# A change to a kernel

A Trainium2 kernel in raw Bass. Each change is traced through the code before it is run; then its result is given, and at the end why.

## The inputs

From the reference program:

~~~python
D_MODEL = 1024
BATCH = 1
SEQ = 256
DEPTH = 1
SSD_HEADS = 16
SSD_HEAD_DIM = 64
SSD_INNER = SSD_HEADS * SSD_HEAD_DIM
SSD_GROUPS = 2
SSD_STATE = 128
SSD_CONV = 4
SSD_CHUNK = 128
CONV_CH = SSD_INNER + 2 * SSD_GROUPS * SSD_STATE
SB_HEADS = 8
SB_HEAD_DIM = 64
SB_INNER = SB_HEADS * SB_HEAD_DIM
SB_BLOCK = 128
N_BRANCH = 2
MEM_LEN = 256
XA_HEADS = 4
XA_HEAD_DIM = 128
XA_INNER = XA_HEADS * XA_HEAD_DIM
N_EXPERTS = 32
TOP_K = 4
D_FF = D_MODEL
SWIGLU_LIMIT = 7.0
SWIGLU_ALPHA = 1.702
MOE_BLOCK = 256
EPS = 1e-6
SPLIT_Z = SSD_INNER
SPLIT_XBC = SPLIT_Z + CONV_CH
SPLIT_DT = SPLIT_XBC + SSD_HEADS
SPLIT_Q = SPLIT_DT + SB_INNER
SPLIT_K = SPLIT_Q + SB_INNER
SPLIT_V = SPLIT_K + SB_INNER
N_IN = SPLIT_V + N_BRANCH * D_MODEL
kernel_name = "hybrid_ssd_stickbreak_moe_block"
~~~

The reference program's inputs, by name, type and shape:

~~~text
x: float32 [1, 256, 1024]
mem: float32 [1, 256, 1024]
g_mix: float32 [1, 1024]
w_in: float32 [1, 1024, 6160]
conv_w: float32 [1, 4, 1536]
conv_b: float32 [1, 1536]
dt_bias: float32 [1, 16]
a_log: float32 [1, 16]
d_skip: float32 [1, 16]
g_ssd: float32 [1, 1024]
w_ssd_out: float32 [1, 1024, 1024]
w_sb_out: float32 [1, 512, 1024]
w_out: float32 [1, 1024, 1024]
g_xattn: float32 [1, 1024]
g_mem: float32 [1, 1024]
w_xq: float32 [1, 1024, 512]
w_xkv: float32 [1, 1024, 1024]
w_xo: float32 [1, 512, 1024]
g_moe: float32 [1, 1024]
w_router: float32 [1, 1024, 32]
b_router: float32 [1, 32]
w_gu: float32 [1, 32, 1024, 2048]
b_gu: float32 [1, 32, 2048]
w_down: float32 [1, 32, 1024, 1024]
b_down: float32 [1, 32, 1024]
g_final: float32 [1024]
~~~

## The kernel

This version passes the check below. Parts that the changes do not touch are left out, as marked.

~~~python
from contextlib import ExitStack
import numpy as np
import concourse.bass as bass
from concourse import mybir
F32 = mybir.dt.float32
F32R = mybir.dt.float32r
BF16 = mybir.dt.bfloat16
U32 = mybir.dt.uint32
I32 = mybir.dt.int32
ALU = mybir.AluOpType
ACT = mybir.ActivationFunctionType
AX = mybir.AxisListType
# ... lines 13 to 24 left out
NE, TOPK, FF = 32, 4, 1024
# ... lines 26 to 44 left out
GU_PR = KD // 2
EXP_PR = GU_PR + FF // P // 4
# ... lines 47 to 65 left out
CHUNKS = [(n, c) for n, st in enumerate(STRIPES) for c in range(st[3] // 4)]
# ... lines 67 to 69 left out
FRONT_CH = len(CHUNKS)
# ... lines 71 to 74 left out
    before = EMPTIED[:EMPTIED.index(n) + 1]
# ... lines 76 to 82 left out
LAST_RAW = FRONT_CH - RING_SPLIT
# ... lines 84 to 96 left out
    return dict(lo_tile(m, k) for k in range(KT))
def lo_count(m):
    return lo_tile(m, KT - 1)
def hi_count(m, k):
    return k + 1 if m == 0 else KT + m
def halves_pair(m):
    return (HALF_SLOT + 2 * (m % SPLIT)) // 2
QUADS = 5
RING_QUADS = RING // 4
KV_QUAD, SPARE_QUAD = RING_QUADS, RING_QUADS + 1
QUAD_ORDER = [KV_QUAD, 0, 1, 2, SPARE_QUAD]
STEP_PR = BODY * EXP_PR
assert (LAST_RAW % RING_SPLIT, RING_SPLIT, X_SLOT) == (2, 5, 5)
assert STEP_PR % OLD_PAIRS == 0
assert PAIRS == 2 * QUADS and halves_pair(FRONT_CH - 3) == 3 and halves_pair(FRONT_CH - 1) == 5
DN_PR = EXP_PR - GU_PR
MAIN_PR = NE * EXP_PR
def gu_at(n, c):
    return c if n == 0 else n * EXP_PR - DN_PR + c
def dn_at(n, c):
    return (n + 1) * EXP_PR - DN_PR + GU_PR + c if n < NE - 1 else MAIN_PR - DN_PR + c
ONCE = PAIRS
GATHERED_IN = {3: (0, 2, 4, 6), **{n: (2 * (n % GE),) for n in range(GE, NE - GE)}}
GATHERS_BY = {n: GE + sum(len(GATHERED_IN.get(i, ())) for i in range(n + 1)) for n in range(NE)}
TURNED_IN = 6
BIASED_IN = (29, 30)
FIN_IN = (28, 29)
EARLY = [(0, 3), (1, 0), (1, 1), (0, 2), (0, 0), (1, 2), (1, 3)]
HALVED = 5 * QUADS
SHIFTED = 2 * HALVED
LAST_WHOLE = MAIN_PR // 2 - 11
def home(m):
    return (m - (ONCE < m < SHIFTED)) % PAIRS
def whole(quad):
    return HALVED <= quad <= LAST_WHOLE
def pair_sem(m):
    return home(m) - home(m) % 2 if whole(m // 2) else home(m)
def pair_filled(m):
    if m == ONCE:
        return 16
    return 16 * sum(i != ONCE and pair_sem(i) == pair_sem(m) and not (whole(i // 2) and i % 2)
                    for i in range(m + 1 if not whole(m // 2) else m - m % 2 + 1))
def last_user(m):
    return max(i for i in range(m - m % 2 if whole(m // 2) else m)
               if i != ONCE and (home(i) == home(m) or whole(m // 2) and home(i) // 2 == home(m) // 2))
TR_X, TR_Y, TR_MEM, TR_MERGED, TR_H1, TR_H2 = range(6)
NORMED = [1, 3, 5]
WARM = (18, 8, 4)
XLO = {TR_MERGED: (2, 4)}
# ... lines 146 to 153 left out
def build(nc, x, mem, g_mix, w_in, conv_w, conv_b, dt_bias, a_log, d_skip, g_ssd, w_ssd_out,
# ... lines 155 to 159 left out
    with ctx:
        def sb(name, shape, dt=F32):
            return ctx.enter_context(nc.sbuf_tensor(name, shape, dt))
        def sem(name):
            return ctx.enter_context(nc.semaphore(name))
# ... lines 165 to 270 left out
        xqT = kT
        hn2 = xn
        prob = xbuf[:, 0:TB * D].rearrange("p (u m) -> p u m", m=T)
        probT = small[:].rearrange("p (h m t) -> p h m t", h=H_XA, m=TB)
        rankx, gatex = (junk_t[:, i * TB * TABW:(i + 1) * TB * TABW].rearrange("p (b e) -> p b e", b=TB)
                        for i in range(2))
        bgu = front_tri[:].rearrange("p a b -> p (a b)")
        hn_hi = nc.alloc_sbuf_tensor_at("hn_hi", [P, TB, D], F32R, offset=h_at)
        hn_lo = nc.alloc_sbuf_tensor_at("hn_lo", [P, TB, D], F32R, offset=xn_at)
        back_hi, back_lo = (nc.alloc_sbuf_tensor_at(f"back_{part}", [P, TB, SW], F32R, offset=xbuf_at + i * TB * SW * 4)
                            for i, part in enumerate(("hi", "lo")))
        first_hot = nc.alloc_sbuf_tensor_at("first_hot", [P, TB, GE * SLOTS], F32R, offset=aligned_of["scr"] + 512 * 4)
        bdn = xs[:, 0, 0:SW]
        gfin = xs[:, 1, :]
        xgT = [xs[:].rearrange("p b d -> p (b d)").rearrange("p (k s) -> p k s", k=KD),
               nT]
        gl = xbuf[:, 0:512]
        ul = xbuf[:, 512:1024]
        sg = xbuf[:, 1024:1536]
        actv = xbuf[:, 1536:2048]
        actT = xbuf[:, 2048:2560].rearrange("p (c s) -> p c s", c=8)
        yb = xbuf[:, 2560:3072]
# ... lines 293 to 298 stand in the diff
        oh4 = scr[:, 2, 0:TB * TOPK * NE].rearrange("p (b j e) -> p b j e", b=TB, j=TOPK)
        ohg = xbuf[:, 2048:2048 + TB * TOPK * NE].rearrange("p (b j e) -> p b j e", b=TB, j=TOPK)
        hotT = scr[:, 3, 2 * P:4 * P].rearrange("p (b t) -> p b t", b=TB)
        sel = scr[:, 3, 0:GE * SLOTS].rearrange("p (e s) -> p e s", e=GE)
        def pair_rows(t):
            return t[:].rearrange("p b (c q k) -> p b c k q", q=P, k=4)
        def paired(t):
            return t[:].rearrange("p b (c k q) -> p b c k q", k=4, q=P)
        def ring_slot(m):
            return ring[:, slot(m), :]
        def quad_home(q):
            r = QUAD_ORDER[q]
            return {KV_QUAD: kv_quad, SPARE_QUAD: spare_quad}[r][:, :, :] if r >= RING_QUADS else \
                ring[:, 4 * r:4 * r + 4, :]
        def pair_home(q):
            return quad_home(q // 2)[:, 2 * (q % 2):2 * (q % 2) + 2, :]
        def main_pair(m):
            return once[:, :, :] if m == ONCE else pair_home(home(m))
        def main_full(m):
            return once_in if m == ONCE else pair_full[pair_sem(m)]
        def quadrant(i):
            return slice(NE * i, NE * i + NE)
        ps = ctx.enter_context(nc.psum_tensor("ps", [P, 8, 512], F32))
        x_in, prm_in, dtw_in, mem_in, late_in, moe_in = map(
            sem, ("x_in", "prm_in", "dtw_in", "mem_in", "late_in", "moe_in"))
        fin_done, fin_out = sem("fin_done"), sem("fin_out")
        slot_full = [sem(f"slot_full{i}") for i in range(RING_SPLIT)]
        pair_full = [sem(f"pair_full{i}") for i in range(PAIRS)]
        over_full = [sem(f"over_full{i}") for i in range(OLD_PAIRS)]
        chunk_used = sem("chunk_used")
        consts = sem("consts")
        sq_done = sem("sq_done")
        rstd, mean_sq = sem("rstd"), sem("mean_sq")
        hi_ready, xhi_ready, xlo_ready = sem("hi_ready"), sem("xhi_ready"), sem("xlo_ready")
        lo_ready = {"dve": sem("lo_ready_dve"), "pool": sem("lo_ready_pool")}
        normed, normed_act, sq_dve = sem("normed"), sem("normed_act"), sem("sq_dve")
        tr_done = sem("tr_done")
        x_hi, x_hi_dve, x_lo, y_hi, y_lo, m_hi, m_lo, h_hi, h_lo = map(
            sem, ("x_hi", "x_hi_dve", "x_lo", "y_hi", "y_lo", "m_hi", "m_lo", "h_hi", "h_lo"))
        table_in = sem("table_in")
        pt_done, pcol_ready = sem("pt_done"), sem("pcol_ready")
        tap_out, conv_done, silu_done = sem("tap_out"), sem("conv_done"), sem("silu_done")
        stripe_out = {"act": sem("stripe_out_act"), "dve": sem("stripe_out_dve"), "conv": conv_done}
        dt_hi, dt_lo, dt_chan, dt_taken = map(sem, ("dt_hi", "dt_lo", "dt_chan", "dt_taken"))
        dt_proj, dt_raw, dt_log, a_ready, da_ready, d_lo_ready = map(
            sem, ("dt_proj", "dt_raw", "dt_log", "a_ready", "da_ready", "d_lo_ready"))
        cs_done, cs_exp, cb_done, cbm_ready = map(sem, ("cs_done", "cs_exp", "cb_done", "cbm_ready"))
        xs_tr, xs_out, xdt_ready = sem("xs_tr"), sem("xs_out"), sem("xdt_ready")
        d_ready, seg_done, e_ready, g_ready, ydiag = map(
            sem, ("d_ready", "seg_done", "e_ready", "g_ready", "ydiag"))
        y_taken = sem("y_taken")
        xw_ready, st_done, st_out, yoff_done, yoff_taken = map(
            sem, ("xw_ready", "st_done", "st_out", "yoff_done", "yoff_taken"))
        silu_z, gate_sig, y_full = sem("silu_z"), sem("gate_sig"), sem("y_full")
        sb_lg, sb_log, sb_sp, sb_acc, sb_min, sb_w, sb_wm, sb_o, sb_out = map(
            sem, ("sb_lg", "sb_log", "sb_sp", "sb_acc", "sb_min", "sb_w", "sb_wm", "sb_o", "sb_out"))
        xa_lg, xa_max, xa_exp, xa_prob, xa_tr, xa_trout, xa_o, xa_oout, xa_olo = map(
            sem, ("xa_lg", "xa_max", "xa_exp", "xa_prob", "xa_tr", "xa_trout", "xa_o", "xa_oout", "xa_olo"))
        xq_half, xq_out, xa_trout_dve, xo_half, h2_added, h2_act, h2_dve, wr_ready = map(
            sem, ("xq_half", "xq_out", "xa_trout_dve", "xo_half", "h2_added", "h2_act", "h2_dve", "wr_ready"))
        rt_done, rt_max, rt_exp, rt_mask, rk_done, rk_ready, gt_out = map(
            sem, ("rt_done", "rt_max", "rt_exp", "rt_mask", "rk_done", "rk_ready", "gt_out"))
        hot_ready, gathered, gather_out = sem("hot_ready"), sem("gathered"), sem("gather_out")
        gl_ready, gu_read, sg_ready, act_ready = map(
            sem, ("gl_ready", "gu_read", "sg_ready", "act_ready"))
        ht_done, ht_out, at_done, at_out, yb_ready, comb_done, y_done, yb_last, up_ready, \
            gatehot_made, sel_ready = map(
            sem, ("ht_done", "ht_out", "at_done", "at_out", "yb_ready", "comb_done", "y_done",
                  "yb_last", "up_ready", "gatehot_made",
                  "sel_ready"))
        hot_kept = sem("hot_kept")
        dve_step, act_step = sem("dve_step"), sem("act_step")
        out_sem, out_ready = sem("out_sem"), sem("out_ready")
        tail_full, seeded, bdn_in, once_in = sem("tail_full"), sem("seeded"), sem("bdn_in"), sem("once_in")
        rounded, hn_lo_ready = sem("rounded"), sem("hn_lo_ready")
        block = ctx.enter_context(nc.Block())
        def low_part(eng, ops, name, m, tiles=range(KT)):
            eng.wait_ge(slot_full[slot(m)], filled(m))
            for k in tiles:
                eng.wait_ge(hi_ready, hi_count(m, k))
                c = slice(k * SW, (k + 1) * SW)
                ops.tensor_tensor(w_lo[:, m % SPLIT, c], ring_slot(m)[:, c], w_hi[:, m % SPLIT, c],
                                  ALU.subtract).then_inc(lo_ready[name], 1)
        def overflow_cond(eng):
            eng.wait_ge(rk_ready, 2)
            return eng.value_load(cnt_i[0:1, 0:1], min_val=0, max_val=T) > SLOTS
        @block.sync
        def _(sp_):
            def gate_up_rows(e, quad):
                src = w_gu[0, bass.ds(e, 1), quad * 4 * P:(quad + 1) * 4 * P, :]
                return src.rearrange("e (p k) n -> p (e k) n", p=P)
            def fetch_gate_up(w, e, c, full):
                sp_.dma_start(w, gate_up_rows(e, c // 2)[:, 2 * (c % 2):2 * (c % 2) + 2, :]).then_inc(full, 16)
            def fetch_quad(m, e, c):
                sp_.dma_start(quad_home(m // 2 % QUADS), gate_up_rows(e, c // 2)).then_inc(main_full(m), 16)
            def fetch_down(w, e, c, full, tail=None):
                src = w_down[0, bass.ds(e, 1), :, :].rearrange("e (p k) n -> p (e k) n", p=P)[:, 4 * c:4 * c + 4, :]
                dst = w.rearrange("p a (k n) -> p (a k) n", k=2)
                if tail is None:
                    sp_.dma_start(dst, src).then_inc(full, 16)
                else:
                    sp_.dma_start(dst[:, 0:2, :], src[:, 0:2, :]).then_inc(full, 16)
                    sp_.dma_start(dst[:, 2:4, :], src[:, 2:4, :]).then_inc(tail, 16)
# ... lines 402 to 405 left out
            def first_free(q):
                r, late = QUAD_ORDER[q // 2], q % 2
                if r == 0:
                    eng, count = lo_count(LAST_RAW + 1 if late else FRONT_CH - 1)
                    sp_.wait_ge(lo_ready[eng], count)
                elif r == 1 and not late:
                    eng, count = lo_count(LAST_RAW + 2)
                    sp_.wait_ge(lo_ready[eng], count)
                    sp_.wait_ge(chunk_used, products_done(FIRST["xq"]))
                elif r == KV_QUAD and not late:
                    sp_.wait_ge(xa_lg, H_XA)
                    sp_.wait_ge(chunk_used, products_done(FIRST["xv"]))
# ... lines 418 to 420 left out
                elif r != SPARE_QUAD:
                    sp_.wait_ge(chunk_used, next(m for m in range(FRONT_CH - SPLIT, FRONT_CH)
# ... lines 423 to 430 left out
            for m, (n, c) in enumerate(CHUNKS):
# ... lines 432 to 453 left out
                if m == CHUNK_AT[(FIRST["xk"], 0)]:
                    fetch_down(main_pair(dn_at(0, 0)), 0, 0, main_full(dn_at(0, 0)))
                if m == CHUNK_AT[(FIRST["xk"], 1)]:
                    sp_.wait_ge(sb_o, 4)
                    for i in range(4):
                        sp_.dma_start(bgu[quadrant(i), :], b_gu[0, :, i * SW:(i + 1) * SW]).then_inc(moe_in, 16)
                if m == CHUNK_AT[(FIRST["xv"], 0)]:
                    sp_.wait_ge(chunk_used, products_done(FIRST["sb_out"] + 2))
                    fetch_down(main_pair(dn_at(0, 1)), 0, 1, main_full(dn_at(0, 1)))
# ... lines 463 to 465 left out
            def pair_free(m):
                if m < dn_at(0, 0):
                    first_free(home(m))
                elif m == ONCE:
                    sp_.wait_ge(seeded, TB)
                    sp_.wait_ge(tr_done, 4 * TR_H2 + 4)
                    sp_.wait_ge(rt_done, TB)
                else:
                    sp_.wait_ge(chunk_used, FRONT_CH + last_user(m) + 1)
            for n, c in EARLY:
                m = gu_at(n, c)
                pair_free(m)
                fetch_gate_up(main_pair(m), n, c, main_full(m))
            for n in range(2, NE + 1):
                for c in range(GU_PR):
                    if n < NE:
                        m = gu_at(n, c)
                        if not whole(m // 2):
                            pair_free(m)
                            fetch_gate_up(main_pair(m), n, c, main_full(m))
                        elif c % 2 == 0:
                            pair_free(m)
                            fetch_quad(m, n, c)
                if n == NE - 3:
                    sp_.wait_ge(chunk_used, FRONT_CH + gu_at(NE - GE - 1, GU_PR))
                    for half in range(2):
                        sp_.dma_start(bdn[quadrant(half), :], b_down[0, :, half * SW:(half + 1) * SW]
                                      ).then_inc(bdn_in, 16)
                for c in range(DN_PR):
                    if n >= 2:
                        m = dn_at(n - 1, c)
                        if not whole(m // 2):
                            pair_free(m)
                            fetch_down(main_pair(m), n - 1, c, main_full(m),
                                       tail_full if m == MAIN_PR - 1 else None)
                        elif c == 0:
                            pair_free(m)
                            fetch_down_quad(m, n - 1)
            def overflow_pairs(it, g):
                for j in range(BODY):
                    for c in range(EXP_PR):
                        m = j * EXP_PR + c
                        sp_.wait_ge(chunk_used, it * STEP_PR + (FRONT_CH + MAIN_PR + m - OLD_PAIRS + 1))
                        w, full = pair_home(m % OLD_PAIRS), over_full[m % OLD_PAIRS]
                        if c < GU_PR:
                            fetch_gate_up(w, g * BODY + j, c, full)
                        else:
                            fetch_down(w, g * BODY + j, c - GU_PR, full)
            with sp_.If(overflow_cond(sp_)):
                sp_.wait_ge(chunk_used, FRONT_CH + MAIN_PR)
                with sp_.Fori(0, NPASS - 1) as p_:
                    with sp_.Fori(0, NIT) as g:
# ... lines 518 to 523 left out
        def _(pool):
# ... lines 525 to 541 left out
            for dst, src, pat, cm, op in ((u_incl, ones, 1, -1, ALU.is_ge), (u_strict, ones, 1, -1, ALU.is_gt),
                                          (l_strict, ones, -1, 1, ALU.is_gt), (nl_incl, nones, -1, 1, ALU.is_ge)):
                nc.gpsimd.affine_select(out=dst[:], in_=src[:], compare_op=op, fill=0.0, base=0,
# ... lines 545 to 578 left out
            for m in range(38, FRONT_CH):
# ... lines 580 to 590 left out
        def _(pe):
# ... lines 592 to 614 left out
            def channel_products(n, src, c, b0, tiles):
# ... lines 616 to 632 left out
                i.then_inc(chunk_used, 1)
            def first_products(c, b0, passes):
# ... lines 635 to 651 left out
                i.then_inc(chunk_used, 1)
# ... lines 653 to 666 left out
            def token_products(n, src, c, b0, tiles, blocks=range(TB), middle=None):
# ... lines 668 to 683 left out
                if b == TB - 1:
                    i.then_inc(chunk_used, 1)
# ... lines 686 to 703 left out
            def ones_products(times, bank=2):
                for _ in range(times):
                    mm(ps[:, bank, 0:P], ones[:], ones[:], start=True, stop=True)
# ... lines 707 to 922 left out
            def h_transposes(half, b, bank):
                for k in range(4):
                    i = nc.tensor.transpose(ps[:, bank, k * P:(k + 1) * P], pair_rows(h)[:, b, half, k, :], ident[:])
# ... lines 926 to 961 left out
            pe.wait_ge(moe_in, 64)
            pe.wait_ge(sel_ready, 1)
            bias(0)
            def gather(k0):
                for k in range(2):
                    c = slice((k0 + k) * P, (k0 + k + 1) * P)
                    for b in range(TB):
                        hot = onehot_r[:, b, :, :].rearrange("p e s -> p (e s)")
                        mm(ps[:, 7, k * T:(k + 1) * T], hn_hi[:, b, c], hot, start=(b == 0), stop=False)
                        i = mm(ps[:, 7, k * T:(k + 1) * T], hn_lo[:, b, c], hot, start=False, stop=(b == 1))
                i.then_inc(gathered, 1)
            def first_gather(k0):
# ... lines 974 to 976 left out
                bank = 7 - k0 // 2 % 2
                for k in range(2):
                    for b in range(TB):
                        i = mm(ps[:, bank, k * T:(k + 1) * T], hn2[:, b, (k0 + k) * P:(k0 + k + 1) * P],
                               onehot[:, b, :, :].rearrange("p e s -> p (e s)"), start=(b == 0), stop=(b == 1))
                i.then_inc(gathered, 1)
            def back_gather(k0):
                pe.wait_ge(rounded, 2)
                pe.wait_ge(hn_lo_ready, 1)
                pe.wait_ge(gather_out, k0 // 2 - 1)
                bank = 7 - k0 // 2 % 2
                for k in range(2):
                    c = slice((k0 - 4 + k) * P, (k0 - 3 + k) * P)
                    for b in range(TB):
                        mm(ps[:, bank, k * T:(k + 1) * T], back_hi[:, b, c], first_hot[:, b, :],
                           start=(b == 0), stop=False)
                        i = mm(ps[:, bank, k * T:(k + 1) * T], back_lo[:, b, c], first_hot[:, b, :],
                               start=False, stop=(b == 1))
                i.then_inc(gathered, 1)
            def turn_gates():
                pe.wait_ge(rt_mask, 3)
                mm(ps[:, 6, T:T + NE], ones_b[:], mask[:, 0, :], start=True, stop=False)
                mm(ps[:, 6, T:T + NE], ones_b[:], mask[:, 1, :], start=False, stop=True).then_inc(rk_done, 1)
                for b in range(TB):
                    for half in range(2):
# ... lines 1002 to 1014 stand in the diff
                for half in range(2):
                    mm(ps[:, 2 * b + half, :], gateT[quadrant(half), b, :], bdn[quadrant(half), :],
                       start=False, stop=False, skip_group_check=True)
            def final_gain(half):
                for c in range(4):
                    g = pcol[:, ROW_FIN + 4 * half + c:ROW_FIN + 4 * half + c + 1].broadcast_to([P, P])
                    i = mm(ps[:, 7, c * P:(c + 1) * P], g, ident[:], start=True, stop=True)
                i.then_inc(fin_done, 1)
            def gate_up(j, homes, with_gathers=False, between=None):
                xg = xgT[j // GE]
                for k in range(KD):
                    if with_gathers and k % 2 == 0:
                        pe.wait_ge(gather_out, k // 2 + 1)
                    if k % 2 == 0:
                        full, count, gu = homes(k // 2)
                        pe.wait_ge(full, count)
                    w = gu[:, k % 2, :]
                    for q in range(2):
                        for half in range(2):
                            i = mm(ps[64 * half:64 * half + 64, 4 + q, :],
                                   xg[:, k, (j % GE) * SLOTS:(j % GE + 1) * SLOTS],
                                   w[:, q * FF + half * 512:q * FF + half * 512 + 512],
                                   start=False, stop=(k == KD - 1), skip_group_check=True)
                    if k % 2:
                        i.then_inc(chunk_used, 1)
                    if with_gathers and k == 3:
                        back_gather(4)
                        back_gather(6)
                    if between is not None and k == 3:
                        between()
            def down(homes, tail=False, between=None, turned=actT):
                for k in range(FF // P):
                    if between is not None and k == 4:
                        between()
                    if k % 4 == 0:
                        full, count, w = homes(k // 4)
                        pe.wait_ge(full, count)
                        w = w.rearrange("p a (k n) -> p (a k) n", k=2)
                    if tail and k == FF // P - 2:
                        pe.wait_ge(tail_full, 16)
                    for half in range(2):
                        i = mm(ps[64 * half:64 * half + 64, 6, :], turned[:, k, :],
                               w[:, k % 4, half * 512:(half + 1) * 512],
                               start=(k == 0), stop=(k == FF // P - 1), skip_group_check=True)
                    if k % 4 == 3:
                        i.then_inc(chunk_used, 1)
            def main_home(m):
                return main_full(m), pair_filled(m), main_pair(m)
            def turn_hot(j, bank=6):
                for b in range(TB):
                    i = nc.tensor.transpose(ps[:, bank, b * P:(b + 1) * P],
                                            gatehot[:, b, j % GE].rearrange("p u s -> p (u s)"), ident[:])
                i.then_inc(ht_done, 1)
            def turn_act():
                for c in range(8):
                    for half in range(2):
                        r = slice(64 * half, 64 * half + 64)
                        i = mm(ps[r, 7, c * 64:(c + 1) * 64], actv[r, c * 64:(c + 1) * 64], ident[r, r],
                               start=True, stop=True)
                i.then_inc(at_done, 1)
            def turn_first():
                pe.wait_ge(act_ready, 1)
                turn_act()
                turn_hot(0)
            for n in range(NE):
                if n == 0:
                    first_gather(0)
# ... lines 1082 to 1084 left out
                gate_up(n % BODY, lambda c, n=n: main_home(gu_at(n, c)), with_gathers=n == 0,
                        between=turn_first if n == 1 else None)
# ... lines 1087 to 1091 left out
                ks = GATHERED_IN.get(n, ())
                if n == GE - 1 or ks and n % GE == 0:
                    pe.wait_ge(hot_ready, n // GE + 2)
                if n == GE - 1:
                    pe.wait_ge(hn_lo_ready, 2)
                if ks:
                    gather(ks[0])
                pe.wait_ge(ht_out, n)
                def second_gather():
                    pe.wait_ge(gather_out, GATHERS_BY[n - 1] + 1)
                    gather(ks[1])
                def turn_last():
                    pe.wait_ge(gu_read, NE)
                    pe.wait_ge(act_ready, NE)
                    turn_act()
                    turn_hot(NE - 1, 4)
                down(lambda c, n=n: main_home(dn_at(n - 1, c)),
                     between=turn_last if n == NE - 1 else second_gather if len(ks) > 1 else None)
                if len(ks) > 2:
                    pe.wait_ge(gather_out, GATHERS_BY[n - 1] + 2)
                    gather(ks[2])
                if n in FIN_IN:
                    final_gain(n - FIN_IN[0])
                if n in BIASED_IN:
                    pe.wait_ge(bdn_in, 32)
                    down_bias(n - BIASED_IN[0])
                if n < NE - 1:
                    if n % GE == GE - 1:
                        pe.wait_ge(sel_ready, n // GE + 2)
                    pe.wait_ge(gu_read, n + 1)
# ... lines 1122 to 1131 stand in the diff
                if n == TURNED_IN:
                    turn_gates()
                if ks:
                    pe.wait_ge(gather_out, GATHERS_BY[n])
                if n in FIN_IN:
                    pe.wait_ge(fin_out, n - FIN_IN[0] + 1)
                pe.wait_ge(act_ready, n + 1)
                turn_act()
                if n == TURNED_IN:
                    pe.wait_ge(gt_out, 1)
                    pe.wait_ge(rk_ready, 1)
                turn_hot(n)
# ... lines 1144 to 1149 stand in the diff
                            it * (16 * STEP_PR // OLD_PAIRS) + 16 * (m // OLD_PAIRS + 1), pair_home(m % OLD_PAIRS))
                for j in range(BODY):
                    n = it * BODY + (NE + j)
                    if j % GE == 0:
                        pe.wait_ge(gather_out, n + GE)
                    gate_up(j, lambda c: over_home(j * EXP_PR + c))
                    if j % GE == 0:
                        pe.wait_ge(hot_ready, it * 2 + (NIT * 2 + j // GE + 2))
                    gather(2 * (j % GE))
                    pe.wait_ge(yb_ready, n + 1)
                    combine()
                    pe.wait_ge(gather_out, n + (GE + 1))
                    pe.wait_ge(act_ready, n + 1)
                    turn_hot(j)
                    turn_act()
                    if j % GE == GE - 1:
                        pe.wait_ge(sel_ready, it * 2 + (NIT * 2 + j // GE + 2))
                    pe.wait_ge(gu_read, n + 1)
                    bias((j + 1) % GE)
                    pe.wait_ge(ht_out, n + 1)
                    pe.wait_ge(at_out, n + 1)
                    down(lambda c: over_home(j * EXP_PR + GU_PR + c))
            with pe.If(overflow_cond(pe)):
                pe.wait_ge(hot_kept, 1)
                pe.wait_ge(hot_ready, NE // GE + 1)
                for j in range(GE):
                    if j:
                        pe.wait_ge(gather_out, NE + j)
                    gather(2 * j)
                pe.wait_ge(sel_ready, NIT * 2 + 1)
                pe.wait_ge(gu_read, NE)
                bias(0)
                with pe.Fori(0, NPASS - 1) as p_:
                    with pe.Fori(0, NIT) as g:
                        overflow_experts(p_ * NIT + g)
                pe.wait_ge(gather_out, NPASS * NE + GE)
                pe.wait_ge(at_out, NPASS * NE)
                final_gain(0)
                pe.wait_ge(fin_out, 3)
# ... lines 1189 to 1195 stand in the diff
            count = [0]
            def step(ins):
                count[0] += 1
                ins.then_inc(act_step, 1)
                act.wait_ge(act_step, count[0])
            sq = [0]
            def squares(src, c0):
                if sq[0]:
                    act.wait_ge(sq_done, sq[0])
                sq[0] += 1
                af(junk[:, 0:src.shape[1]], src, ACT.Square, accum_out=ss[:, c0:c0 + 1]).then_inc(sq_done, 1)
            split = [0]
            def splits_to(last):
                for m in range(split[0], min(last + 1, FRONT_CH)):
                    if m >= SPLIT:
                        act.wait_ge(chunk_used, m - SPLIT + 1)
                    act.wait_ge(slot_full[slot(m)], filled(m))
                    af(w_hi[:, m % SPLIT, :], ring_slot(m), ACT.Copy).then_inc(hi_ready, 1)
                    split[0] = m + 1
            def normalise(dst, src, c0, rstds):
                act.wait_ge(rstd, rstds)
                af(dst[:, 0], src[:, 0], ACT.Copy, scale=ss[:, c0:c0 + 1]).then_inc(normed_act, 1)
            def empty(n, func=ACT.Copy, scale=1.0, ahead=True):
# ... lines 1219 to 1221 left out
                act.wait_ge(chunk_used, products_done(n))
# ... lines 1223 to 1225 left out
                if layout == "channel":
                    src = src.rearrange("p b (c t) -> p (b c) t", t=T)
                    dst = {"q": qT, "k": kT, "xk": xkT, "xq": xqT}[name][:, 0:4, :]
                else:
                    dst = {"v": lambda: v[:, :, :], "xv": lambda: xv,
                           "z": lambda: z[:, :, i * SW:(i + 1) * SW],
                           "gate": lambda: gates[:, :, i * SW:(i + 1) * SW]}[name]()
                return af(dst, src, func, scale=scale).then_inc(stripe_out["act"], 1)
# ... lines 1234 to 1261 left out
            for n in range(3):
                splits_to(products_done(n) + SPLIT - 2)
                act.wait_ge(chunk_used, products_done(n))
# ... lines 1265 to 1399 left out
            act.wait_ge(chunk_used, products_done(n))
# ... lines 1401 to 1416 left out
            def h2_copy(half, b, bank, nth):
                act.wait_ge(tr_done, 4 * TR_H2 + nth)
                af(nT[:, 4 * half:4 * half + 4, b * P:(b + 1) * P], ps[:, bank, :].rearrange("p (k t) -> p k t", k=4),
# ... lines 1420 to 1432 left out
            for b in range(TB):
                af(ps[:, 2 * b:2 * b + 2, :].rearrange("p a d -> p (a d)"), h[:, b], ACT.Copy).then_inc(seeded, 1)
# ... lines 1435 to 1445 left out
            def take_hot(n, dst=hotT, bank=6):
                act.wait_ge(ht_done, n + 1)
                af(dst.rearrange("p b t -> p (b t)"), ps[:, bank, 0:2 * P], ACT.Copy).then_inc(ht_out, 1)
            def take_act(n, dst=actT):
                act.wait_ge(at_done, n + 1)
                af(dst.rearrange("p c s -> p (c s)"), ps[:, 7, :], ACT.Copy).then_inc(at_out, 1)
# ... lines 1452 to 1455 left out
            for n in range(NE):
# ... lines 1457 to 1459 left out
                if n == 2:
                    act.wait_ge(chunk_used, FRONT_CH + ONCE + 1)
# ... lines 1462 to 1469 left out
                else:
                    take_act(n, actT_last)
                    take_hot(n, hotT_last, 4)
            with act.If(overflow_cond(act)):
                act.wait_ge(comb_done, NE - 1)
                act.wait_ge(ht_out, NE)
                af(hotT, hotT_last, ACT.Copy).then_inc(hot_kept, 1)
# ... lines 1477 to 1483 left out
                act.wait_ge(chunk_used, FRONT_CH + NPASS * NE * EXP_PR)
                act.wait_ge(ht_out, NPASS * NE)
                af(hotT_last, hotT, ACT.Copy).then_inc(hot_kept, 1)
                take_gain(2)
                take_gain(3)
            for b in range(TB):
                act.wait_ge(y_done, b + 1)
                squares(ps[:, 2 * b:2 * b + 2, :].rearrange("p a d -> p (a d)"), 12 + b)
        @block.vector
        def _(dve):
# ... lines 1494 to 1499 left out
            def squares(dst, src, c0):
                V.tensor_tensor_reduce(out=dst[:, 1, :], in0=src[:, 1, :], in1=src[:, 1, :], scale=1.0, scalar=0.0,
                                       op0=ALU.mult, op1=ALU.add,
                                       accum_out=ss[:, c0 + 1:c0 + 2]).then_inc(sq_dve, 1)
            def normalise(dst, src, c0, blocks=(1,)):
                for b in blocks:
                    V.tensor_scalar(dst[:, b], src[:, b], ss[:, c0 + b:c0 + b + 1], None,
# ... lines 1507 to 1699 left out
            for n in range(2):
                c = slice(n * SW, (n + 1) * SW)
                s = FIRST["ssd_out"] + 2 * n
                dve.wait_ge(chunk_used, products_done(s))
# ... lines 1704 to 1707 left out
                dve.wait_ge(chunk_used, products_done(s))
# ... lines 1709 to 1719 left out
            def add_stripe(name, n):
                s = FIRST[name] + n
                hc = h[:, :, n * SW:(n + 1) * SW]
                dve.wait_ge(chunk_used, products_done(s))
# ... lines 1724 to 1758 left out
            def h2_copy(half, b, bank, nth):
                dve.wait_ge(tr_done, 4 * TR_H2 + nth)
                V.tensor_copy(nT[:, 4 * half:4 * half + 4, b * P:(b + 1) * P],
                              ps[:, bank, :].rearrange("p (k t) -> p k t", k=4)).then_inc(h2_dve, 1)
# ... lines 1763 to 1769 left out
            dve.wait_ge(chunk_used, products_done(n))
# ... lines 1771 to 1794 left out
            def next_onehot(col, ins_sem, dst=onehot_r):
                for b in range(TB):
                    i = V.tensor_tensor(dst[:, b], iota_b,
# ... lines 1798 to 1801 left out
            def take_gathered(buf, k0, bank=7):
                g = gmoe[:, k0:k0 + 2].unsqueeze(2).broadcast_to([P, 2, T])
                V.tensor_tensor(buf[:, k0:k0 + 2, :], ps[:, bank, :].rearrange("p (k s) -> p k s", k=2), g,
# ... lines 1805 to 1824 left out
            V.memset(yb, 0.0).then_inc(yb_ready, 1)
            first_taken(4)
            first_taken(6)
            def selections(gr, n, hot=onehot_r):
                dve.wait_ge(hot_ready, gr + 1)
                for b in range(TB):
                    i = V.tensor_tensor(gatehot[:, b],
                                        hot[:, b].unsqueeze(2).broadcast_to([P, GE, 2, SLOTS]),
                                        gatex[:, b, bass.ds(gr * GE, GE)].unsqueeze(2).unsqueeze(2)
                                        .broadcast_to([P, GE, 2, SLOTS]), ALU.mult)
                i.then_inc(gatehot_made, 1)
                dve.wait_ge(gathered, n + GE)
                dve.wait_ge(gatehot_made, gr + 1)
                next_onehot(gr * GE + GE, hot_ready)
            def activations(n, used):
                dve.wait_ge(chunk_used, used)
                V.tensor_scalar(gl, ps[:, 4, :], LIM, None, ALU.min).then_inc(gl_ready, 1)
                V.tensor_scalar(ul, ps[:, 5, :], LIM, -LIM, ALU.min, ALU.max).then_inc(gu_read, 1)
                dve.wait_ge(gl_ready, n + 1)
                dve.wait_ge(gu_read, n + 1)
                V.scalar_tensor_tensor(out=ul, in0=ul, scalar=1.0, in1=gl, op0=ALU.add,
                                       op1=ALU.mult).then_inc(up_ready, 1)
                dve.wait_ge(up_ready, n + 1)
# ... lines 1848 to 1858 stand in the diff
                        dve.wait_ge(ht_done, n)
                    selections(n // GE, n, onehot if n == 0 else onehot_r)
                activations(n, FRONT_CH + gu_at(n, GU_PR))
                for i, k0 in enumerate(GATHERED_IN.get(n, ())[:3]):
                    dve.wait_ge(gathered, GATHERS_BY[n - 1] + i + 1)
                    take_gathered(xgT[1 - n // GE % 2], k0)
                if n % GE == GE - 1:
                    next_sel(n + 1)
                if n > 0:
                    take_down(FRONT_CH + dn_at(n - 1, DN_PR), n - 1 if n > 1 else None).then_inc(yb_ready, 1)
                for k0 in GATHERED_IN.get(n, ())[3:]:
                    dve.wait_ge(gathered, GATHERS_BY[n])
                    take_gathered(xgT[1 - n // GE % 2], k0)
                if n == TURNED_IN:
                    dve.wait_ge(gt_out, 1)
                    V.tensor_reduce(cnt_f[:], ps[:, 6, T:T + NE], AX.X, ALU.max).then_inc(rk_ready, 1)
                    dve.wait_ge(rk_ready, 1)
                    V.tensor_copy(cnt_i[:], cnt_f[:]).then_inc(rk_ready, 1)
            def overflow_experts(it):
                for j in range(BODY):
                    n = it * BODY + (NE + j)
                    take_down(it * STEP_PR + (FRONT_CH + MAIN_PR + j * EXP_PR), n - 1).then_inc(yb_ready, 1)
                    if j % GE == 0:
                        selections(it * 2 + (NIT * 2 + j // GE), n)
                    activations(n, it * STEP_PR + (FRONT_CH + MAIN_PR + j * EXP_PR + GU_PR))
                    dve.wait_ge(gathered, n + GE + 1)
                    take_gathered(xgT[1 - j // GE], 2 * (j % GE))
                    if j % GE == GE - 1:
                        next_sel((it * 2 + (NIT * 2 + j // GE + 1)) * GE)
            with dve.If(overflow_cond(dve)):
                dve.wait_ge(fin_out, 2)
                dve.wait_ge(hot_kept, 1)
                for j in range(GE):
                    dve.wait_ge(gathered, NE + j + 1)
                    take_gathered(xgT[0], 2 * j)
                with dve.Fori(0, NPASS - 1) as p_:
                    with dve.Fori(0, NIT) as g:
                        overflow_experts(p_ * NIT + g)
# ... lines 1897 to 1903 stand in the diff
                dve.wait_ge(rstd, 7 + b)
                V.scalar_tensor_tensor(out=xn[:, b, :], in0=whole[b], scalar=ss[:, 12 + b:13 + b], in1=gfin,
                                       op0=ALU.mult, op1=ALU.mult).then_inc(out_ready, 1)
_INS = ["x", "mem", "g_mix", "w_in", "conv_w", "conv_b", "dt_bias", "a_log", "d_skip", "g_ssd", "w_ssd_out",
        "w_sb_out", "w_out", "g_xattn", "g_mem", "w_xq", "w_xkv", "w_xo", "g_moe", "w_router", "b_router",
        "w_gu", "b_gu", "w_down", "b_down", "g_final"]
def kernel(**inputs):
    import concourse.bacc as bacc
    from concourse.bass_utils import run_bass_kernel_spmd
    nc = bacc.Bacc("TRN2", target_bir_lowering=False, num_devices=1, dynamic_dma_scratch_size=1024)
    arrays, args = {}, []
    for name in _INS:
        a = np.ascontiguousarray(inputs[name])
        arrays[f"in_{name}"] = a
        args.append(nc.dram_tensor(f"in_{name}", a.shape, mybir.dt.from_np(a.dtype), kind="ExternalInput").ap())
    args.append(nc.dram_tensor("out_h", (1, T, D), F32, kind="ExternalOutput").ap())
    build(nc, *args)
    r = run_bass_kernel_spmd(nc, [arrays], core_ids=[0])
    return r.results[0]["out_h"]
~~~

## The check

Each version is built for the chip and then run in the instruction-level simulator with its race detector on. The run must end, and the outputs must be finite and agree with the reference within bounds. A version can fail by a data race, a semaphore race, a deadlock, NaN or inf, wrong values, a read of memory that it has not written, or a refusal by the build. The simulator fills memory that was never written with NaN and refuses most reads of bytes that still belong to an earlier tile. The race detector takes semaphore waits and drains, with what follows from them, as order. Queue order serves between TensorE's matmuls and transposes, except in the row-tile case below; on another engine it does not order a compute instruction's write after an earlier compute instruction's read, whatever the distance. It also counts as data races, when nothing orders them, two engines on one PSUM bank and 32-partition quadrant, reads included; two matmuls from different row tiles of one tiling mode into one bank and quadrant; and two Pool instructions in which different Q7 cores both read or both write the same 16 partitions, the cores being counted from each operand's start partition. A wait on an engine's compute instruction covers its earlier compute instructions. Most reads of SBUF or PSUM bytes last written under another tensor's name are refused, padding included.

## Change 1, to the kernel above

~~~diff
--- before.py
+++ after.py
@@ -293,6 +293,7 @@
         nT_flat = nT[:].rearrange("p k t -> p (k t)")
         actT_last = nT_flat[:, 0:512].rearrange("p (c s) -> p c s", c=8)
         hotT_last = nT_flat[:, 512:768].rearrange("p (b t) -> p b t", b=TB)
+        yb_end = nT_flat[:, 768:1280]
         onehot = scr[:, 0, :].rearrange("p (b e s) -> p b e s", b=TB, e=GE)
         onehot_r = nc.alloc_sbuf_tensor_at("onehot_r", [P, TB, GE, SLOTS], F32R, offset=aligned_of["scr"])
         gatehot = scr[:, 1:3, :].rearrange("p b (e u s) -> p b e u s", e=GE, u=2)
@@ -1002,13 +1003,13 @@
                         t = mm(ps[quadrant(half), 6, b * P:(b + 1) * P], gate_d[:, b, :], ident[:],
                                start=True, stop=True)
                 t.then_inc(rk_done, 1)
-            def combine(done=comb_done, each=False, hot=hotT):
+            def combine(done=comb_done, each=False, hot=hotT, y=yb):
                 for b in range(TB):
                     if b and each:
                         i.then_inc(done, 1)
                     for half in range(2):
                         r = slice(64 * half, 64 * half + 64)
-                        i = mm(ps[:, 2 * b + half, :], hot[r, b, :], yb[r, :], start=False, stop=False,
+                        i = mm(ps[:, 2 * b + half, :], hot[r, b, :], y[r, :], start=False, stop=False,
                                skip_group_check=True)
                 i.then_inc(done, 1)
             def down_bias(b):
@@ -1122,10 +1123,10 @@
                     bias((n + 1) % GE)
                 if n == 1:
                     pe.wait_ge(seeded, TB)
+                if n == NE - 1:
+                    break
                 pe.wait_ge(yb_ready, n + 1)
                 combine()
-                if n == NE - 1:
-                    break
                 if len(ks) > 3:
                     pe.wait_ge(gather_out, GATHERS_BY[n - 1] + 3)
                     gather(ks[3])
@@ -1144,6 +1145,8 @@
             pe.wait_ge(ht_out, NE)
             pe.wait_ge(at_out, NE)
             down(lambda c: main_home(dn_at(NE - 1, c)), tail=True, turned=actT_last)
+            pe.wait_ge(yb_ready, NE)
+            combine()
             def overflow_experts(it):
                 def over_home(m):
                     return (over_full[m % OLD_PAIRS],
@@ -1189,7 +1192,7 @@
                 final_gain(1)
                 pe.wait_ge(hot_kept, 2)
             pe.wait_ge(yb_last, 1)
-            combine(y_done, each=True, hot=hotT_last)
+            combine(y_done, each=True, hot=hotT_last, y=yb_end)
         @block.scalar
         def _(act):
             af = nc.scalar.activation
@@ -1848,11 +1851,11 @@
                 dve.wait_ge(sg_ready, n + 1)
                 V.tensor_tensor(actv.rearrange("s (k q) -> s k q", k=8), ul.rearrange("s (q k) -> s k q", k=8),
                                 sg.rearrange("s (q k) -> s k q", k=8), ALU.mult).then_inc(act_ready, 1)
-            def take_down(used, combined):
+            def take_down(used, combined, dst=yb):
                 dve.wait_ge(chunk_used, used)
                 if combined is not None:
                     dve.wait_ge(comb_done, combined)
-                return V.tensor_copy(yb, ps[:, 6, :])
+                return V.tensor_copy(dst, ps[:, 6, :])
             for n in range(NE):
                 if n % GE == 0:
                     if n > 0:
@@ -1897,7 +1900,7 @@
                 dve.wait_ge(chunk_used, FRONT_CH + NPASS * NE * EXP_PR)
                 dve.wait_ge(comb_done, NPASS * NE - 1)
                 dve.wait_ge(fin_out, 4)
-            take_down(FRONT_CH + NE * EXP_PR, NE - 1).then_inc(yb_last, 1)
+            take_down(FRONT_CH + NE * EXP_PR, None, yb_end).then_inc(yb_last, 1)
             whole = [ps[:, 2 * b:2 * b + 2, :].rearrange("p a d -> p (a d)") for b in range(TB)]
             dve.wait_ge(fin_out, 2)
             for b in range(TB):
~~~

### Trace

1. The diff, hunk by hunk.
 - Hunk 1 adds `yb_end = nT_flat[:, 768:1280]`, 512 columns of nT beside `actT_last` (0:512) and `hotT_last` (512:768).
 - Hunk 2 gives `combine` an operand `y`, default `yb`. It accumulates into PSUM banks 0 to 3.
 - Hunk 3 moves the `break` at `n == NE - 1` above `pe.wait_ge(yb_ready, n + 1)` and `combine()`.
 - Hunk 4 puts `pe.wait_ge(yb_ready, NE)` and `combine()` after the last `down`.
 - Hunk 5 makes the `y_done` combine read `yb_end`.
 - Hunk 6 gives `take_down` a destination.
 - Hunk 7 makes the last `take_down` write `yb_end` with no `comb_done` wait.

2. Hunk 1, space and name. `h2_copy` writes `nT[:, 4 * half:4 * half + 4, b * P:(b + 1) * P]`, so nT has 8 x 256 = 2048 columns. Columns 768:1280 are in bounds and overlap neither neighbour. No memory is added, since this is a view of nT. Its producer is the final DVE `tensor_copy`, under nT's own name, before `yb_last`. The source is 512 PSUM columns and the destination 512 SBUF columns, which the Vector engine may access.

3. Hunk 1, earlier readers of those columns. nT is `xgT[1]`. With `BODY * EXP_PR` steps and `j // GE` picking the buffer, experts 28 to 31 read nT through `gate_up`. Could the final copy overwrite columns that `gate_up(31)` still reads? The copy waits for `FRONT_CH + NE * EXP_PR` on `chunk_used`, which the last `down` completes. That comes after `gate_up(31)` in TensorE order, and the Trainium skill's page on TensorE says matmuls complete in program order. This closes. The DVE gather writes to nT were consumed by those `gate_up` calls, so they are ordered too.

4. Hunks 2 and 5. The final combine waits `yb_last` 1, which is incremented by the copy into `yb_end`. Rows r of `hotT_last` and `y` both start at 0 or 64, as with `yb`. Closed by `pe.wait_ge(yb_last, 1)`.

5. Semaphore values for the moved combine. GU_PR = 4, EXP_PR = 6, DN_PR = 2, MAIN_PR = 192. The lines that handle n = 0 after `gate_up` are partly left out. `turn_first` at n = 1, and the waits `comb_done` n-1 in `take_down` at n, imply that combines start at n = 1. On that basis combine n brings `comb_done` to n: 1 at n = 1, 15 at n = 15, 30 at n = 30. The moved one makes it 31.
 - DVE at n = 31 runs `take_down(FRONT_CH + dn_at(30, 2), 30)`, where dn_at(30, 2) = 186 - 2 + 4 + 2 = 190. It needs `chunk_used` FRONT_CH + 190 and `comb_done` 30. Both are reached without the moved combine, so no cycle arises.
 - It raises `yb_ready` to 32, counting the memset as 1. `pe.wait_ge(yb_ready, NE)` is met.

6. Does `hotT` still hold expert 30's data when the moved combine runs? The last turn goes through `take_hot(n, hotT_last, 4)`, so `hotT` is not overwritten in the main path. On overflow, ACT waits `comb_done` NE - 1 = 31 before `af(hotT, hotT_last, ...)`, and 31 is now reached by the moved combine. Closed by that wait.

7. Does `yb` still hold expert 30's output? The final copy now writes `yb_end`. On overflow the first `take_down` has n - 1 = 31 and waits `comb_done` 31 before overwriting `yb`. That also closes.

8. The removed position of the wait. In the old order at n = 31, TensorE ran `down` for expert 30, then `pe.wait_ge(yb_ready, 32)`, then combine, then the break, then `down` for expert 31. What else did that wait hold? `down` writes `ps[64 * half:64 * half + 64, 6, :]` with `start=(k == 0)`. DVE's `take_down` reads `ps[:, 6, :]`. Bank 6 carries expert 30's result until the DVE copy that raises `yb_ready` to 32.

9. The new TensorE order at n = 31, traced.
 - `down` of expert 30 issues its last matmul and `chunk_used` becomes FRONT_CH + 190.
 - `ks` is empty, as `GATHERED_IN` ends at 27. FIN_IN is (28, 29) and BIASED_IN is (29, 30), so neither adds a wait. `n < NE - 1` is false. The `break` is taken.
 - The printed lines next are `pe.wait_ge(ht_out, NE)` and `pe.wait_ge(at_out, NE)`, then `down(..., tail=True, turned=actT_last)`.
 Lines 1122 to 1149 are all printed, so no hidden wait stands between them.

10. Could `ht_out` 32 or `at_out` 32 imply the DVE copy? Both come from ACT copies of banks 4 and 7, released by `turn_last`, which runs inside expert 30's `down` at k = 4. `turn_last` waits `gu_read` 32 and `act_ready` 32, and DVE produces both in `activations(31)`. DVE issues `take_down` after `activations(31)`, and that copy cannot start before `chunk_used` FRONT_CH + 190, raised at k = 7. So these semaphores can all be full before the copy begins. They do not cover it.

11. Could the weight wait cover it? `main_home(dn_at(31, 0))` waits for a DMA whose release is `chunk_used` of an earlier user of the slot, a TensorE count, and `tail_full` is likewise a DMA count. Neither depends on the DVE copy into `yb`. At m = 190 and 191 the only inputs are transfers that may have landed earlier.

12. So the matmul of expert 31 with `start=True` writes bank 6, all quadrants, unordered with the DVE read of bank 6 for expert 30. Both become runnable from the same last matmul of expert 30. For contrast, n = 2: `pe.wait_ge(yb_ready, 3)` stands before `turn_hot(2)` writes bank 6, and n = 30 has `pe.wait_ge(yb_ready, 31)` in the same place. Only the last trip has lost the guard. The new wait in hunk 4 comes after the write. The Trainium skill's PSUM page says TensorE writing and VectorE reading one bank and quadrant together is a collision that hardware does not arbitrate.

13. Remaining place: the final copy without `comb_done`. It follows the last `down` by `chunk_used` and touches only nT, while the moved combine reads `yb` and `hotT`. No conflict there.

14. Weighing. Counts, names and space hold, and no wait becomes unsatisfiable. The certain fault is the missing order between DVE's read of bank 6 for expert 30 and the last `down`'s write. The race detector needs only the absent order, so it is met on any schedule. Wrong values could follow, but rank behind it. The forecast is a data race on PSUM bank 6.

Verdict before the run: it fails with a data race (chance of passing: 4 in 100).

### Result

The version failed with a data race.

~~~text
PsumBankConflict: PSUM bank conflict (core 0): PE WRITE(ps) and the earlier DVE READ(ps) both use PSUM bank 6, partitions 0-31, and nothing orders them: the earlier instruction is DVE instruction #458 and engine PE is only synchronized with DVE instructions through #456.
Prior Instruction I-9016 : DVE TensorCopy wait:S[comb_done]>=30 out=[dt.float32@xbuf_set+2560:[[3072, 128], [1, 512]]] in=[dt.float32@ps_set+3072:[[4096, 128], [1, 512]]]  update:S[yb_ready]++1
Current Instruction I-6398 :  PE Matmult wait:S[pair_full0]>=320 out=[dt.float32@ps_set+3072:[[4096, 64], [1, 512]]] in=[dt.float32@kv_quad_54_set:[[8192, 128], [1, 512]], dt.float32@nT_set:[[2048, 128], [1, 64]]] start_tensor_calc=True stop_tensor_calc=False tile_size=(128, 64) tile_position=(0, 0) 
~~~

## Trying a fix

Step 12 of the trace found this fault. DVE #458 is its copy of expert 30's rows: it waits comb_done 30, reads bank 6 and writes yb. The matmul with the nT operand is its last down, and PE knows DVE only through #456. The wait for yb_ready 32 must precede that down; the combine may stay behind it.

~~~diff
--- before.py
+++ after.py
@@ -1145,6 +1145,6 @@
             pe.wait_ge(ht_out, NE)
             pe.wait_ge(at_out, NE)
+            pe.wait_ge(yb_ready, NE)
             down(lambda c: main_home(dn_at(NE - 1, c)), tail=True, turned=actT_last)
-            pe.wait_ge(yb_ready, NE)
             combine()
             def overflow_experts(it):
~~~

The wait for yb_ready 32 now stands before the first write of bank 6 by expert 31, so the DVE copy is finished there, and it still covers the later combine's read of yb. That copy needs only chunk_used FRONT_CH + 190 and comb_done 30, both earlier on TensorE, so no cycle arises. No count or space changes. The remaining risk is a hidden fault around yb_end in nT or in left-out lines; the printed waits appear to order its uses. Chance of passing: 93 in 100.

The patched version passed the check.

The run confirms that the wait for `yb_ready` 32 before the tail `down` removes the conflict; the patched version was not run on a chip. It cures the fault. Given up is any overlap of that `down` with the DVE copy; the late `combine()` and `yb_end` stay. The forecast says the copy "needs only" two waits, but in DVE's program it also follows `activations(31)` and `next_sel(32)`. The body of `next_sel` is left out, so for that part it is the run that shows that no cycle arises.

## Why change 1 failed

The deciding rule is in the check's text and the Trainium skill's PSUM page: two engines on one bank and quadrant must be ordered. Before the change, `pe.wait_ge(yb_ready, n + 1)` ahead of the `break` did this at n = 31. By that page a chip raises `PSUM_COLLISION` and colliding reads mostly get wrong data if the accesses overlap. An early `start=True` write could also replace expert 30's result.

The trace in hindsight. The forecast of the trace was right. Steps 8 to 12 decided it, and they hold: step 8 found what the removed wait protected, and steps 10 and 11 ruled out `ht_out`, `at_out` and the weight wait. Recounted: dn_at(30, 2) = 186 - 2 + 4 + 2 = 190 and `yb_ready` = 1 + 31 = 32. Step 13 says that the final copy "touches only nT", but it also reads bank 6; its `chunk_used` wait puts that read after the last `down`. Step 5 inferred the first combine from partly hidden lines, and steps 3 and 9 use BODY or GE, whose definitions are left out. The patched version keeps `yb_end` in nT and the late combine, so those also pass the check.

To carry over. When a wait moves later together with the work it fed, list what else it protected: here the semaphore of a PSUM evacuation also held back the next write with `start=True` to the same bank.
